# Hybrid layer: windowed pooling, gated recurrence and gated feed-forward, with caches

A Trainium2 kernel in raw Bass, and a series of changes to it. Each change is traced through the code, then its result is given.

The kernel streams weight units through `raw`. ACT and Vector split each unit into a high and a low part, and PE adds three products per tile in PSUM. The units feed four groups of windowed pooling, eight recurrent heads, an output projection and a gated feed-forward in four blocks, with RMS statistics between them. ACT evaluates functions and copies PSUM, Vector scales and gates, Pool does window sums, keys, squares and masked values, and DMA queues move weights and states. Each engine runs its own program, with `Fori` loops for heads and units, and named semaphores such as `hi_ready`, `lo_ready`, `piece_used`, `unit_read` and `sc_zero` order all work between engines.

## The inputs

The reference program's inputs, by name, type and shape:

~~~text
x_prompt: float32 [1, 256, 2048]
x_sample: float32 [8, 8, 2048]
cache_pool: float32 [1, 8, 15, 1024]
state_hgrn: float32 [1, 8, 8, 128, 128]
lb_param: float32 [2, 1024]
norm1: float32 [1, 2048]
w_in: float32 [1, 2048, 5120]
w_pool: float32 [1, 4, 256, 256]
pool_scale: float32 [1, 1024]
hg_norm: float32 [1, 1024]
w_o: float32 [1, 2048, 2048]
norm2: float32 [1, 2048]
w_gate: float32 [1, 2048, 5632]
w_up: float32 [1, 2048, 5632]
w_down: float32 [1, 5632, 2048]
norm_f: float32 [2048]
~~~

## The kernel

This version passes the check below. Parts that the changes do not touch are left out, as marked.

~~~python
from contextlib import ExitStack
import concourse.bass as bass
from concourse import mybir
F32 = mybir.dt.float32
F32R = mybir.dt.float32r
BF16 = mybir.dt.bfloat16
U32 = mybir.dt.uint32
ALU = mybir.AluOpType
ACT = mybir.ActivationFunctionType
MUL, ADD, SUB = ALU.mult, ALU.add, ALU.subtract
P = 128
D = 2048
KD = D // P
HD = D // 2
TP, NB, TS = 256, 8, 8
NS = NB * TS
HB, HS = NB // 2, NS // 2
N = TP + NS
CH = 128
NC = TP // CH
PW = 1024
WINDOWS = (2, 4, 8, 16)
NG = len(WINDOWS)
GC = PW // NG
CACHE = max(WINDOWS) - 1
HEADS = 8
FF = 5632
KF = FF // P
BLOCKS = 4
KB = KF // BLOCKS
EPS = 1e-6
LP, LS = 7, 3
PARAMS = (("norm1", KD), ("norm2", KD), ("norm_f", KD), ("lb_param", 2 * HEADS),
          ("pool_scale", PW // P), ("hg_norm", HEADS))
C_ID = 0
C_AI = C_ID + P
C_MP = C_AI + P
C_MS = C_MP + LP * P
C_BM = C_MS + LS * (NS // 2)
C_IC = C_BM + NB // 2
C_END = C_IC + NG * 16
# ... lines 42 to 44 left out
QSTEP = 32
F0 = O0 + KD
PER_BLOCK = 2 * KB + KD
PUTS = LP + LS + 2
# ... lines 49 to 67 left out
def hybrid_kernel(nc, cache_pool, state_hgrn, w_in, w_pool, w_o, w_gate, w_up, w_down,
                  consts, x_turned, w_first_two, w_first_pool, params,
                  y_turned, pool_prompt, hgrn_prompt, pool_sample, hgrn_sample):
    def by_rows(w):
        return w.rearrange("(k p) c -> p k c", p=P)
# ... lines 73 to 75 left out
    with ctx:
        def keep(name, shape, dt=F32):
            return ctx.enter_context(nc.sbuf_tensor(name, shape, dt))
        def region(stack, tensors):
            return [stack.enter_context(nc.sbuf_tensor(n, s, d)) for n, s, d in tensors]
# ... lines 81 to 83 left out
        def sem(name):
            return ctx.enter_context(nc.semaphore(name))
# ... lines 86 to 123 left out
        UW = CACHE + TP + NB * (CACHE + TS)
# ... lines 125 to 133 left out
        vv, = region(late, [("vv", [P, N], F32)])
        tm, qm = region(late, [("tm", [P, 3, P], F32), ("qm", [P, NB * QSTEP], F32)])
        vt, kt = region(late, [("vt", [P, 3, P], F32), ("kt", [P, 2, P], F32)])
        sc, scs = region(late, [("sc", [P, NC, CH], F32), ("scs", [P, P], F32)])
        s0, sn = region(late, [("s0", [P, NB, P], F32), ("sn", [P, NB, P], F32)])
        k3, v3 = region(late, [("k3", [P, 2, P], F32R), ("v3", [3 * HS, 2, P], F32R)])
        vm, = region(late, [("vm", [P, 2, HB, P], F32R)])
        s1, s2, dg = region(late, [("s1", [P, P], F32), ("s2", [P, P], F32), ("dg", [P, N], F32)])
        late.close()
        early.close()
        bank = [ctx.enter_context(nc.psum_tensor(f"bank{i}", [P, 512], F32)) for i in range(8)]
# ... lines 145 to 152 left out
        CHUNKS = ((0, 2), (2, 4), (4, 6), (6, 8), (8, 10), (10, 12), (12, 14), (14, 16))
        BEHIND = (1, 3, 5, 7, 9, 11, 13)
        raw_loaded = [sem("raw_loaded0"), sem("raw_loaded1")]
        hi_ready, lo_ready, piece_used, unit_read = (sem(n) for n in ("hi_ready", "lo_ready", "piece_used", "unit_read"))
        ident_loaded, masks_loaded, par_loaded, wp_loaded, cache_loaded, s0_loaded = (
            sem(n) for n in ("ident_loaded", "masks_loaded", "par_loaded", "wp_loaded",
                             "cache_loaded", "s0_loaded"))
        x_loaded = [sem(f"x_loaded{chunk}") for chunk in range(len(CHUNKS))]
        w_first = [sem(f"w_first{chunk}") for chunk in range(len(CHUNKS))]
        w2_loaded = [sem("w2_loaded0"), sem("w2_loaded1")]
        first_hi, first_lo, w3_loaded = (sem(n) for n in ("first_hi", "first_lo", "w3_loaded"))
        fill_done, lb_max, lb_exp, lb_ready = (
            sem(n) for n in ("fill_done", "lb_max", "lb_exp", "lb_ready"))
        dve_link, newton_step = sem("dve_link"), sem("newton_step")
        xsq_act, xsq_dve, first_kept, rms_sum, rms_mean, rms_std, stat_mm = (
            sem(n) for n in ("xsq_act", "xsq_dve", "first_kept", "rms_sum", "rms_mean", "rms_std", "stat_mm"))
        ahi_ready, alo_ready = (sem(n) for n in ("ahi_ready", "alo_ready"))
        t_ones, tails_ready, sc_zero, acc_zero, pad_zero, cache_tr, cache_in, win_step, win_ready, fix_ready, pooled_ready, po_hi_s, po_lo_s = (
            sem(n) for n in ("t_ones", "tails_ready", "sc_zero", "acc_zero", "pad_zero", "cache_tr", "cache_in", "win_step", "win_ready", "fix_ready",
                             "pooled_ready", "po_hi_s", "po_lo_s"))
        pool_mm, mp_hi_s, mp_lo_s, st_tr, st_copied, out_done = (
            sem(n) for n in ("pool_mm", "mp_hi_s", "mp_lo_s", "st_tr", "st_copied", "out_done"))
        zf_tanh, f_ready, prod_ready, q_ready, qr_ready, qm_ready, kx_ready, km_ready = (
            sem(n) for n in ("zf_tanh", "f_ready", "prod_ready", "q_ready", "qr_ready", "qm_ready", "kx_ready",
                             "km_ready"))
        v_tr, k_tr, vt_ready, kt_ready, vm_ready, sc_mm, sc_put, put_go = (
            sem(n) for n in ("v_tr", "k_tr", "vt_ready", "kt_ready", "vm_ready", "sc_mm", "sc_put", "put_go"))
        v3_hi, v3_lo, k3_lo = (sem(n) for n in ("v3_hi", "v3_lo", "k3_lo"))
        st_mm, s1_ready, s2_ready, s2_stored, sdec_ready, sn_mm, sn_ready, sn_stored = (
            sem(n) for n in ("st_mm", "s1_ready", "s2_ready", "s2_stored", "sdec_ready", "sn_mm", "sn_ready", "sn_stored"))
        o_mm, o_squared, o_std, o_rec, o_scaled, o_back = (
            sem(n) for n in ("o_mm", "o_squared", "o_std", "o_rec", "o_scaled", "o_back"))
        g_act, gated, gm_hi, gm_lo, oss_fill, qm_zero = (
            sem(n) for n in ("g_act", "gated", "gm_hi", "gm_lo", "oss_fill", "qm_zero"))
        x1_sq, x1_acc, h2_hi, h2_lo = (sem(n) for n in ("x1_sq", "x1_acc", "h2_hi", "h2_lo"))
        ffn_mean, gate_act, hid_ready, hid_hi, hid_lo = (
            sem(n) for n in ("ffn_mean", "gate_act", "hid_ready", "hid_hi", "hid_lo"))
        yg_ready, x2_sq, x2_acc, last_sq, y_mean, y_scaled, y_diag, y_spread = (
            sem(n) for n in ("yg_ready", "x2_sq", "x2_acc", "last_sq", "y_mean", "y_scaled", "y_diag", "y_spread"))
        block = ctx.enter_context(nc.Block())
        def after(eng, semaphore, value):
            if not isinstance(value, int) or value > 0:
                eng.wait_ge(semaphore, value)
        HALF = ((0, 8), (8, 16))
# ... lines 197 to 199 left out
        def side_by_side(w, chunk):
            return w[:, :, CHUNKS[chunk][0] * P:CHUNKS[chunk][1] * P].rearrange("p u (k c) -> p k u c", c=P)
        HALF_D = ((0, 8), (8, KB))
        Y_TOKENS = (0, P, N - P)
        Y_PIECES = ((0, 2), (2, 4), (4, 7), (7, 10), (10, 13), (13, 16))
        def blocks_of(ap, level, n):
            return ap[:, 0:n].rearrange("p (m a j) -> p m a j", a=2, j=2 ** level)
# ... lines 207 to 212 left out
        def second_turned(ap):
            return ap[:, CH:TP][:, ::-1]
        def half_of(ap, level, a):
            return ap.rearrange("p (m a j) -> p m a j", a=2, j=2 ** level)[:, :, a, :]
        def spaced(ap):
            return ap.rearrange("p (g t) -> p g t", t=HS)[:, :, 0:2 * TS]
        def spaced_half(ap, level):
            return spaced(ap).rearrange("p g (m a j) -> p g m a j", a=2, j=2 ** level)[:, :, :, 1, :]
        def grouped(ap, level):
            return ap.rearrange("p (g m j) -> p g m j", g=NB // 2, j=2 ** level)
# ... lines 223 to 233 left out
        def right_half(ap, level):
            return ap.rearrange("p (m a j) -> p m a j", a=2, j=2 ** level)[:, :, 1, :]
        def kept(u):
            return xsq[:, 12 + u, :]
# ... lines 238 to 295 left out
        def _(pe):
            def unit(n, par_, rhs, halves=HALF, between=(None, None), tile_wait=None,
                     after_tile=None, own_bank=None, read=None):
                after(pe, unit_read, n - 1 if read is None else read)
                last_k = halves[1][1] - 1
                for p, (k0, k1) in enumerate(halves):
                    pe.wait_ge(hi_ready, 2 * n + p - 3)
                    pe.wait_ge(lo_ready, 2 * n + p - 3)
                    for k in range(k0, k1):
                        if tile_wait is not None:
                            tile_wait(k)
                        r_hi, r_lo = rhs(k)
                        cols = slice(k * P, (k + 1) * P)
                        out = (zb[par_] if own_bank is None else own_bank)[:, 0:N]
                        pe.matmul(out, whi[:, par_, cols], r_hi, start=(k == 0), stop=False)
                        pe.matmul(out, whi[:, par_, cols], r_lo, start=False, stop=False)
                        last = pe.matmul(out, wlo[:, par_, cols], r_hi, start=False, stop=(k == last_k))
                        if k == k1 - 1:
                            last.then_inc(piece_used, 1)
                        if after_tile is not None:
                            after_tile(k)
                    if between[p] is not None:
                        between[p]()
            def a_rhs(k):
                return a_hi[:, k, :], a_lo[:, k, :]
# ... lines 321 to 324 left out
            def h_rhs(k):
                return h_hi[:, k, :], h_lo[:, k, :]
# ... lines 327 to 353 left out
            def cache_tiles(g):
# ... lines 355 to 357 left out
                for c in range(2):
                    cols = slice((2 * g + c) * P, (2 * g + c + 1) * P)
                    last = pe.transpose(OT[:, c * P:c * P + NB * CACHE], cache_t[:, cols],
                                        ident[0:NB * CACHE, 0:NB * CACHE])
                last.then_inc(cache_tr, 1)
            def pool_states(g):
                pe.wait_ge(tails_ready, g + 1)
                after(pe, st_copied, g)
                for c in range(2):
                    last = pe.transpose(TK[0:NS + CACHE, c * P:(c + 1) * P], tails[:, c, :], ident)
                last.then_inc(st_tr, 1)
            def pool_product(g):
                pe.wait_ge(po_hi_s, 2 * g + 2)
                pe.wait_ge(po_lo_s, 2 * g + 2)
                for ct, bk in enumerate((SA, SB)):
                    if g >= 1:
                        pe.wait_ge(mp_lo_s, 2 * (g - 1) + ct + 1)
                    cols = slice(ct * P, (ct + 1) * P)
                    for kc in range(2):
# ... lines 377 to 387 left out
            def fifth_end():
                pool_states(1)
# ... lines 390 to 392 left out
            def sixth_end():
                pool_states(2)
# ... lines 395 to 403 left out
            def rec_scores(r, n):
# ... lines 405 to 408 left out
                pe.transpose(TK[0:NS, TP:TP + P], ks[LS], ident).then_inc(k_tr, 1)
                pe.wait_ge(mp_lo_s, HEADS)
                pe.wait_ge(q_ready, r + 1)
                pe.wait_ge(qr_ready, (LP + 1) * (r + 1))
# ... lines 413 to 473 left out
            def rec_out(r):
                after(pe, gated, r)
                pe.wait_ge(s1_ready, r + 1)
                pe.wait_ge(sc_put, PUTS * (r + 1))
                pe.matmul(OT[:, 0:P], sc[:, 0, :], vt[:, 0, :], start=True, stop=True)
                pe.matmul(OT[:, P:TP], sc[:, 1, :], vt[:, 1, :], start=True, stop=False)
                pe.matmul(OT[:, P:TP], qr[LP][:, CH:TP], s1[:, :], start=False, stop=True)
                pe.matmul(OT[:, TP:TP + P], scs[:, :], vt[:, 2, :], start=True, stop=False)
                rec_s0(r)
                pe.wait_ge(vm_ready, r + 1)
                pe.wait_ge(k3_lo, r + 1)
                for i, bk in enumerate((SA, SB)):
                    last = pe.matmul(bk[:, :].rearrange("p (b v) -> p b v", v=P), k3[:, i, :], vm[:, i, :, :],
                                     start=True, stop=True)
                last.then_inc(sn_mm, 1)
            def rec_back(r):
                pe.wait_ge(o_scaled, r + 1)
                pe.transpose(OT[:, 0:P], tm[:, 0, :], ident)
                pe.transpose(OT[:, P:TP], tm[:, 1, :], ident)
                pe.transpose(OT[:, TP:TP + P], tm[:, 2, :], ident).then_inc(o_back, 1)
# ... lines 494 to 497 left out
            unit(H0 + 1, 1, a_rhs)
            unit(H0 + 2, 0, a_rhs, between=(lambda: pool_product(NG - 1), None))
            def scored_late(n, par_, r):
                unit(n, par_, a_rhs, between=(None, lambda: rec_scores(r, n)))
            def state_and_out(n, par_, r):
                unit(n, par_, a_rhs, between=(lambda: rec_state(r), lambda: rec_out(r)))
            def turned_early(n, par_, r):
                unit(n, par_, a_rhs, between=(lambda: rec_back(r), None))
            scored_late(H0 + 3, 1, 0)
            with pe.Fori(0, HEADS - 1) as i:
# ... lines 508 to 510 left out
                scored_late(H0 + 4 * i + 7, 1, i + 1)
            def part_of(j, k0, k1, used=0):
                for k in range(k0, k1):
                    if k % 8 == 0:
                        pe.wait_ge(hi_ready, 2 * (O0 + j) + k // 8 - 3)
                        pe.wait_ge(lo_ready, 2 * (O0 + j) + k // 8 - 3)
                    r_hi, r_lo = m_rhs(k)
                    cols = slice(k * P, (k + 1) * P)
                    out = zb[j][:, 0:N]
                    pe.matmul(out, whi[:, j, cols], r_hi, start=(k == 0), stop=False)
                    pe.matmul(out, whi[:, j, cols], r_lo, start=False, stop=False)
                    last = pe.matmul(out, wlo[:, j, cols], r_hi, start=False, stop=(k == KD - 1))
                if used:
                    last.then_inc(piece_used, used)
            own = KD - 1
            pe.wait_ge(unit_read, O0 - 1)
            pe.wait_ge(mp_lo_s, HEADS)
            pe.wait_ge(gm_hi, HEADS - 1)
            pe.wait_ge(gm_lo, HEADS - 1)
            part_of(0, 0, 8, used=1)
            rec_state(HEADS - 1)
            part_of(0, 8, own)
            rec_out(HEADS - 1)
            pe.wait_ge(unit_read, O0)
            part_of(1, 0, 10)
            rec_back(HEADS - 1)
            part_of(1, 10, own)
            pe.wait_ge(gm_hi, HEADS)
            pe.wait_ge(gm_lo, HEADS)
            part_of(0, own, KD, used=1)
            part_of(1, own, KD, used=2)
            with pe.Fori(1, KD // 2) as i:
                for k in range(2):
                    unit(O0 + 2 * i + k, k, m_rhs)
            def a2_tile(k):
                pe.wait_ge(h2_hi, k + 1)
                pe.wait_ge(h2_lo, k + 1)
            def rms_second():
                pe.wait_ge(x1_acc, KD)
                pe.matmul(TV[:, 0:N], ones[:, :], acc[:, :], start=True, stop=True).then_inc(stat_mm, 1)
            def ffn(b, first, final):
                n0 = F0 + PER_BLOCK * b
                if first:
                    unit(n0, 0, a_rhs, between=(rms_second, None), tile_wait=a2_tile)
                    unit(n0 + 1, 1, a_rhs)
                with pe.Fori(1 if first else 0, KB) as j:
                    unit(n0 + 2 * j, 0, a_rhs)
                    unit(n0 + 2 * j + 1, 1, a_rhs)
                nd = n0 + 2 * KB
                def h_tile(k):
                    pe.wait_ge(hid_hi, KB * b + k + 1)
                    pe.wait_ge(hid_lo, KB * b + k + 1)
                unit(nd, 0, h_rhs, HALF_D, tile_wait=h_tile)
                unit(nd + 1, 1, h_rhs, HALF_D)
                with pe.Fori(1, KD // 2 - 1 if final else KD // 2) as j:
                    for k in range(2):
                        unit(nd + 2 * j + k, k, h_rhs, HALF_D)
                if final:
                    def square_columns(squares, first):
                        for c, t0 in enumerate(Y_TOKENS):
                            last = pe.matmul(TV[:, 0:3], squares[:, t0:t0 + P], pick[:, 2 - c:5 - c],
                                             start=first and c == 0, stop=not first and c == 2)
                        return last
                    def early_sum():
                        pe.wait_ge(x2_acc, KD - 1)
                        square_columns(acc, True)
                    unit(nd + KD - 2, 0, h_rhs, HALF_D)
                    unit(nd + KD - 1, 1, h_rhs, HALF_D, between=(None, early_sum))
                    pe.wait_ge(last_sq, 1)
# ... lines 580 to 587 left out
        def _(act):
            def split_hi(n, par_, halves=HALF):
                act.wait_ge(raw_loaded[par_], 8 * (n - par_) - 16)
                for p, tiles in enumerate(halves):
                    hi_piece(n, par_, p, tiles)
# ... lines 593 to 605 left out
            def cache_copy(g):
                act.wait_ge(cache_tr, g + 1)
                after(act, pooled_ready, g - 1)
                act.wait_ge(pad_zero, 1)
                for c in range(2):
                    seqs = uu[:, g % 2, c, CACHE + TP:UW].rearrange("p (b t) -> p b t", b=NB)[:, :, 0:CACHE]
                    last = act.activation(seqs, OT[:, c * P:c * P + NB * CACHE].rearrange("p (b t) -> p b t", b=NB),
                                          ACT.Copy)
                last.then_inc(cache_in, 1)
            first_piece(0)
            act.wait_ge(par_loaded, 16)
# ... lines 617 to 643 left out
            def tail_copy(g):
                act.wait_ge(unit_read, U0 + 2 * g + 2)
                act.wait_ge(cache_in, g + 1)
                after(act, st_tr, g)
                for c in range(2):
# ... lines 649 to 652 left out
                    last = act.activation(tails[:, c, NS:], row[:, TP:TP + CACHE], ACT.Copy)
                last.then_inc(tails_ready, 1)
            def state_copy(g):
                act.wait_ge(st_tr, g + 1)
                act.activation(st_new[:, g * TP:(g + 1) * TP], TK[0:NS + CACHE, 0:TP], ACT.Copy).then_inc(st_copied, 1)
            def pool_split(g):
                act.wait_ge(wp_loaded, 16)
                after(act, pool_mm, 2 * g)
                act.activation(wp_hi[:, :, :], wp[:, g, :, :], ACT.Copy).then_inc(po_hi_s, 1)
                act.wait_ge(pooled_ready, g + 1)
                act.activation(po_hi[:, :, :], pooled[:, :, :], ACT.Copy).then_inc(po_hi_s, 1)
            def pool_hi(g):
                for ct, bk in enumerate((SA, SB)):
                    j = 2 * g + ct
                    act.wait_ge(pool_mm, j + 1)
                    act.activation(bp_hi[:, j, :], bk[:, 0:N], ACT.Copy, scale=pcol("pool_scale", j)).then_inc(mp_hi_s, 1)
# ... lines 669 to 698 left out
            def silu_q(h, n):
                act.wait_ge(unit_read, n + 1)
                act.activation(zq[:, :], zq[:, :], ACT.Silu).then_inc(q_ready, 1)
# ... lines 702 to 711 left out
            def rec_tokens(r):
                act.wait_ge(k_tr, r + 1)
                after(act, sn_mm, r)
                act.activation(kt[:, 0:2, :], TK[:, 0:TP].rearrange("p (c v) -> p c v", c=2), ACT.Copy)
                sample_rows(k3, TK, (0, 2)).then_inc(kt_ready, 1)
                act.wait_ge(v_tr, r + 1)
                act.activation(vt[:, 0:2, :], TV[:, 0:TP].rearrange("p (c v) -> p c v", c=2), ACT.Copy)
                act.activation(vt[0:NS, 2, :], TV[0:NS, TP:TP + P], ACT.Copy).then_inc(vt_ready, 1)
                sample_rows(v3, TV, (0, 1)).then_inc(v3_hi, 1)
            def rec_squares(r, silu_next=True):
# ... lines 722 to 760 left out
            def turn(n, h, r):
                rec_tokens(r)
                silu_g(r, n - 1)
                decayed(r)
                split_hi(n + 1, 1)
                forget(h, n)
                split_hi(n + 2, 0)
                rec_squares(r)
                load_s0(h)
                rec_stores(r)
                rec_scale(r)
                silu_q(h, n + 1)
                split_hi(n + 3, 1)
                gate_split(r)
            split_hi(H0 + 1, 1)
            tail_copy(NG - 1)
            state_copy(NG - 1)
            act.wait_ge(st_copied, NG)
            act.dma_start(pool_sample[0, :, CACHE - TS:CACHE, :], st_new[0:NS, :]).then_inc(out_done, 16)
            act.dma_start(pool_prompt[0, 0], st_new[NS:NS + CACHE, :]).then_inc(out_done, 16)
            act.wait_ge(t_ones, 1)
            act.activation(warm[:, 0:1], epst[:, 0:1], ACT.Silu)
            pool_hi(2)
            forget(0, H0)
            split_hi(H0 + 2, 0)
            pool_split(NG - 1)
            silu_q(0, H0 + 1)
            split_hi(H0 + 3, 1)
            pool_hi(NG - 1)
            act.wait_ge(sc_zero, 1)
            act.dma_start(s0[:, :, :], state_hgrn[0, :, 0, :, :].rearrange("b k v -> k b v")).then_inc(s0_loaded, 16)
            split_hi(H0 + 4, 0)
            act.wait_ge(out_done, 48)
            with act.Fori(0, HEADS - 1) as i:
                turn(H0 + 4 * i + 4, i + 1, i)
                split_hi(H0 + 4 * i + 8, 0)
            rec_tokens(HEADS - 1)
            silu_g(HEADS - 1, O0 - 1)
            decayed(HEADS - 1)
            split_hi(O0 + 1, 1)
            act.activation(warm[:, 0:1], epst[:, 0:1], ACT.Sqrt)
            rec_squares(HEADS - 1, silu_next=False)
            act.wait_ge(raw_loaded[0], 8 * (O0 + 2) - 16)
            hi_piece(O0 + 2, 0, 0, HALF[0])
            rec_scale(HEADS - 1)
# ... lines 806 to 813 left out
            with act.Fori(1, KD // 2) as i:
                for k in range(2):
                    split_hi(O0 + 1 + 2 * i + k, 1 - k)
                    h2_part(2 * i + k)
            def silu(n):
# ... lines 819 to 823 left out
            def ffn(b, first, final):
                n0 = F0 + PER_BLOCK * b
                def pair(j, halves):
                    split_hi(n0 + 2 * j + 1, 1)
                    silu(n0 + 2 * j)
                    split_hi(n0 + 2 * j + 2, 0, halves)
                    hidden_hi(KB * b + j, j)
                if first:
                    split_hi(n0 + 1, 1)
                    act.wait_ge(stat_mm, 1)
                    act.activation(sg[:, :], TV[:, 0:N], ACT.Sqrt, bias=epst[:, 0:1], scale=1.0 / D).then_inc(rms_std, 1)
                    act.activation(hid[:, :], TV[:, 0:N], ACT.Identity, bias=epst[:, 0:1], scale=1.0 / D)\
                       .then_inc(ffn_mean, 1)
                    silu(n0)
                    split_hi(n0 + 2, 0)
                    hidden_hi(0, 0)
                with act.Fori(1 if first else 0, KB - 1) as j:
                    pair(j, HALF)
                pair(KB - 1, HALF_D)
                nd = n0 + 2 * KB
                def y_part(j):
                    act.wait_ge(unit_read, nd + j + 1)
                    act.activation(yg[:, j, :], x1[:, j, :], ACT.Copy, scale=pcol("norm_f", j)).then_inc(yg_ready, 1)
                if not final:
                    with act.Fori(0, KD // 2 - 1) as j:
                        split_hi(nd + 2 * j + 1, 1, HALF_D)
                        split_hi(nd + 2 * j + 2, 0, HALF_D)
                    split_hi(nd + KD - 1, 1, HALF_D)
                    split_hi(nd + KD, 0)
                else:
                    act.wait_ge(s2_stored, 16 * HEADS)
                    act.wait_ge(sn_stored, 16 * HEADS)
                    split_hi(nd + 1, 1, HALF_D)
                    y_part(0)
                    act.activation(warm[:, 1:2], epst[:, 0:1], ACT.Sqrt)
                    split_hi(nd + 2, 0, HALF_D)
                    y_part(1)
                    with act.Fori(1, KD // 2 - 1) as j:
                        split_hi(nd + 2 * j + 1, 1, HALF_D)
                        y_part(2 * j)
                        split_hi(nd + 2 * j + 2, 0, HALF_D)
                        y_part(2 * j + 1)
                    split_hi(nd + KD - 1, 1, HALF_D)
                    y_part(KD - 2)
                    y_part(KD - 1)
                    act.wait_ge(stat_mm, 2)
                    act.activation(ystat[:, 0, :], TV[:, 0:3], ACT.Sqrt, bias=epst[:, 0:1]).then_inc(rms_std, 1)
                    act.activation(ystat[:, 1, :], TV[:, 0:3], ACT.Identity, bias=epst[:, 0:1]).then_inc(y_mean, 1)
            ffn(0, True, False)
            with act.Fori(1, BLOCKS - 1) as b:
                ffn(b, False, False)
            ffn(BLOCKS - 1, False, True)
            store_turned(act, 1)
        @block.vector
        def _(dve):
            links = [0]
            def link(ins):
                links[0] += 1
                ins.then_inc(dve_link, 1)
                dve.wait_ge(dve_link, links[0])
            def split_lo(n, par_, halves=HALF):
                for p, tiles in enumerate(halves):
                    lo_piece(n, par_, p, tiles)
            def lo_piece(n, par_, p, tiles):
                dve.wait_ge(hi_ready, 2 * n + p - 3)
                cols = slice(tiles[0] * P, tiles[1] * P)
                dve.tensor_tensor(wlo[:, par_, cols], raw[:, par_, cols], whi[:, par_, cols].bitcast(F32), SUB)\
                   .then_inc(lo_ready, 1)
            def done(n):
                dve.wait_ge(piece_used, 2 * n + 2)
# ... lines 894 to 920 left out
            def lower_bound():
                dve.wait_ge(lb_exp, 1)
                link(dve.tensor_tensor(lbt[:, 3, :], lbt[:, 1, :], lbt[:, 2, :], ADD))
                link(dve.reciprocal(lbt[:, 0, :], lbt[:, 3, :]))
                link(dve.tensor_tensor(lbt[:, 4, :], lbt[:, 1, :], lbt[:, 0, :], MUL))
                dve.tensor_scalar(lbt[:, 5, :], lbt[:, 4, :], -0.5, 0.5, MUL, ADD)
                dve.tensor_scalar(lbt[:, 3, :], lbt[:, 4, :], 0.5, 0.5, MUL, ADD).then_inc(lb_ready, 1)
# ... lines 928 to 966 left out
            newton(rbc[:, :], xsq[:, 2, :], xsq[:, 3, :])
            dve.wait_ge(pad_zero, 1)
            def u_part(ft):
                g, c = ft // 2, ft % 2
                if g:
                    done(U0 + ft)
                else:
                    dve.wait_ge(first_kept, ft + 1)
                after(dve, pooled_ready, g - 1)
                after(dve, tails_ready, g - 1)
                row = uu[:, g % 2, c, :]
                z = kept(c) if g == 0 else (SC, TV)[c] if g == 1 else zb[c]
                dve.tensor_tensor(row[:, CACHE:CACHE + TP], z[:, 0:TP], rbc[:, 0:TP], MUL)
                dve.tensor_tensor(row[:, CACHE + TP:UW].rearrange("p (b t) -> p b t", b=NB)[:, :, CACHE:CACHE + TS],
                                  z[:, TP:N].rearrange("p (b t) -> p b t", b=NB),
                                  rbc[:, TP:N].rearrange("p (b t) -> p b t", b=NB), MUL).then_inc(unit_read, 1)
            def pool_means(g):
                win = (wa, wb, wa, wb)[g]
                inv = 1.0 / WINDOWS[g]
                dve.wait_ge(win_ready, g + 1)
                after(dve, po_hi_s, 2 * g)
                after(dve, po_lo_s, 2 * g)
                dve.tensor_tensor(pooled[:, :, 0:16], win[:, :, CACHE:CACHE + 16],
                                  cst[:, C_IC + 16 * g:C_IC + 16 * g + 16].unsqueeze(1).to_broadcast([P, 2, 16]),
                                  MUL).then_inc(fix_ready, 1)
                for c in range(2):
                    def seqs(ap):
                        return ap[:, c, CACHE + TP:UW].rearrange("p (b t) -> p b t", b=NB)[:, :, CACHE:CACHE + TS]
                    dve.scalar_tensor_tensor(out=pooled[:, c, TP:N].rearrange("p (b t) -> p b t", b=NB),
                                             in0=seqs(win), scalar=inv, in1=seqs(uu[:, g % 2]), op0=MUL, op1=SUB)
                dve.scalar_tensor_tensor(out=pooled[:, :, 16:TP], in0=win[:, :, CACHE + 16:CACHE + TP], scalar=inv,
                                         in1=uu[:, g % 2, :, CACHE + 16:CACHE + TP], op0=MUL, op1=SUB)
                dve.wait_ge(fix_ready, g + 1)
                dve.tensor_tensor(pooled[:, :, 0:16], pooled[:, :, 0:16], uu[:, g % 2, :, CACHE:CACHE + 16], SUB)\
                   .then_inc(pooled_ready, 1)
            def pool_split(g):
                dve.wait_ge(po_hi_s, 2 * g + 1)
                dve.tensor_tensor(wp_lo[:, :, :], wp[:, g, :, :], wp_hi[:, :, :].bitcast(F32), SUB).then_inc(po_lo_s, 1)
                dve.wait_ge(po_hi_s, 2 * g + 2)
                split_rest(po_lo[:, :, :], pooled[:, :, :], po_hi[:, :, :]).then_inc(po_lo_s, 1)
            def pool_lo(g):
                for ct, bk in enumerate((SA, SB)):
                    j = 2 * g + ct
                    dve.wait_ge(mp_hi_s, j + 1)
                    dve.scalar_tensor_tensor(out=bp_lo[:, j, :], in0=bk[:, 0:N], scalar=pcol("pool_scale", j),
                                             in1=bp_hi[:, j, :].bitcast(F32), op0=MUL, op1=SUB).then_inc(mp_lo_s, 1)
            lo_piece(U0 + 4, 0, 1, HALF[1])
            u_part(0)
            u_part(1)
            lo_piece(U0 + 5, 1, 0, HALF[0])
            u_part(2)
            u_part(3)
            dve.wait_ge(masks_loaded, 16)
            lo_piece(U0 + 5, 1, 1, HALF[1])
            pool_means(0)
            u_part(4)
            split_lo(U0 + 6, 0)
            pool_split(0)
            lo_piece(U0 + 7, 1, 0, HALF[0])
            pool_means(1)
            u_part(5)
            lo_piece(U0 + 7, 1, 1, HALF[1])
            lower_bound()
            pool_lo(0)
            u_part(6)
            pool_split(1)
            split_lo(U0 + 8, 0)
            pool_means(2)
            pool_lo(1)
            pool_split(2)
            u_part(7)
            def products(h):
                dve.wait_ge(f_ready, h + 1)
                after(dve, sdec_ready, h)
                after(dve, kx_ready, (LP + 1) * h)
                for l in range(LP):
                    if l:
                        dve.wait_ge(prod_ready, LP * h + l)
                    m = (N if l < LS else TP) // 2 ** (l + 1)
                    dve.tensor_tensor(tl[l + 1][:, 0:m // 2, 1:3], prod_in(l, 1), prod_in(l, 2), MUL)\
                       .then_inc(prod_ready, 1)
            def queries(h):
                dve.wait_ge(q_ready, h + 1)
                after(dve, o_mm, h)
                dve.tensor_tensor(qr[0][:, :].rearrange("p (m a) -> p m a", a=2),
                                  zq[:, :].rearrange("p (m a) -> p m a", a=2), tl[0][:, :, 1:3], MUL)\
                   .then_inc(qr_ready, 1)
                for l in range(LP):
                    n = N if l < LS - 1 else TP
                    dve.wait_ge(qr_ready, (LP + 1) * h + l + 1)
                    if l == LS - 1:
                        dve.tensor_tensor(qm[:, :].rearrange("p (b t) -> p b t", t=QSTEP)[:, :, 0:TS]
                                          .rearrange("p b (a j) -> p b a j", a=2),
                                          blocks_of(qr[l][:, TP:N], l, NS), times(l, NS, 0, TP), MUL).then_inc(qm_ready, 1)
                    dve.tensor_tensor(blocks_of(qr[l + 1], l, n), blocks_of(qr[l], l, n), times(l, n, 0), MUL)\
                        .then_inc(qr_ready, 1)
# ... lines 1063 to 1132 left out
            def values(n, par_):
                done(n)
                turned(n, par_).then_inc(unit_read, 1)
            def turn(n, h, r):
                scaled(n - 1, 1, zf[:, :]).then_inc(unit_read, 1)
                rec_scores(r)
                rec_sample_lo(r)
                rec_state(r)
                split_lo(n + 1, 1)
                dve.wait_ge(g_act, r + 1)
                scaled(n, 0, zf[:, :]).then_inc(unit_read, 1)
                rec_sample_state(r)
                products(h)
                split_lo(n + 2, 0)
                rec_newton(r)
                scaled(n + 1, 1, zq[:, :]).then_inc(unit_read, 1)
                split_lo(n + 3, 1)
                queries(h)
                dve.wait_ge(o_back, r + 1)
                rec_gate(r, turned_bank())
                gate_lo(r)
                values(n + 2, 0)
            split_lo(H0 + 1, 1)
            pool_lo(2)
            scaled(H0, 0, zf[:, :]).then_inc(unit_read, 1)
            split_lo(H0 + 2, 0)
            pool_means(NG - 1)
            pool_split(NG - 1)
            dve.wait_ge(t_ones, 1)
            products(0)
            scaled(H0 + 1, 1, zq[:, :]).then_inc(unit_read, 1)
            split_lo(H0 + 3, 1)
            pool_lo(NG - 1)
            dve.wait_ge(st_tr, NG)
            dve.wait_ge(pool_mm, 2 * NG)
            dve.memset(sc[:, :, :], 0.0)
            dve.memset(qm[:, :], 0.0)
            dve.memset(vt[:, 2, :], 0.0)
            dve.memset(k3[3 * HS:P, :, :].bitcast(F32), 0.0)
            dve.memset(vm[3 * HS:P, :, :, :].bitcast(F32), 0.0)
            dve.memset(scs[:, :], 0.0).then_inc(sc_zero, 1)
            dve.wait_ge(sc_zero, 1)
            queries(0)
            values(H0 + 2, 0)
            split_lo(H0 + 4, 0)
            with dve.Fori(0, HEADS - 1) as i:
                turn(H0 + 4 * i + 4, i + 1, i)
                split_lo(H0 + 4 * i + 8, 0)
            scaled(O0 - 1, 1, zf[:, :]).then_inc(unit_read, 1)
            rec_scores(HEADS - 1)
            rec_sample_lo(HEADS - 1)
            rec_state(HEADS - 1)
            split_lo(O0 + 1, 1)
            rec_newton(HEADS - 1)
            rec_sample_state(HEADS - 1)
            lo_piece(O0 + 2, 0, 0, HALF[0])
            dve.wait_ge(o_back, HEADS)
            rec_gate(HEADS - 1, turned_bank())
            gate_lo(HEADS - 1)
            def mixed_sum(j, k):
                done(O0 + j)
# ... lines 1194 to 1275 left out
        def _(pool):
            for q in range(2):
                last = pool.memset(uu[:, q, :, 0:CACHE], 0.0)
            last.then_inc(pad_zero, 1)
            pool.wait_ge(newton_step, 3)
            for l in range(LP + 1):
                last = pool.memset(tl[l][:, :, :], 1.0)
            last.then_inc(t_ones, 1)
            steps = 0
            for g, w in enumerate(WINDOWS):
                pool.wait_ge(unit_read, U0 + 2 * g + 2)
                pool.wait_ge(cache_in, g + 1)
                after(pool, pooled_ready, g)
                src, dst, spare, first = uu[:, g % 2], wa, wb, 1
                span = 1
                while span < w:
# ... lines 1292 to 1294 left out
                    if span < w:
                        ins.then_inc(win_step, 1)
                        steps += 1
                        pool.wait_ge(win_step, steps)
                    else:
                        ins.then_inc(win_ready, 1)
                    src, dst, spare, first = dst, spare, dst, first + span
            def rec_sample(r):
                pool.wait_ge(v3_lo, r + 1)
                after(pool, sn_mm, r)
                shape = [3 * HS, HB, P]
                for i in range(2):
                    last = pool.tensor_tensor(vm[0:3 * HS, i, :, :], v3[:, i:i + 1, :].bitcast(F32).to_broadcast(shape),
                                              cst[0:3 * HS, C_BM:C_BM + HB].unsqueeze(2).to_broadcast(shape), MUL)
                last.then_inc(vm_ready, 1)
            def keys(h):
                pool.wait_ge(f_ready, h + 1)
                after(pool, sc_mm, 3 * h)
                after(pool, k_tr, h)
                spans = [(lambda ap: ap[:, 0:CH], 0, CH, 0), (second_turned, CH, CH, 1)]
                for part, t0, n in [s[:3] for s in spans] + [(lambda ap: ap[:, TP:N], TP, NS)]:
                    last = pool.tensor_tensor(part(kx0).rearrange("p (m a) -> p m a", a=2),
                                              ones[:, 0:1].unsqueeze(2).to_broadcast([P, n // 2, 2]),
                                              tl[0][:, t0 // 2:(t0 + n) // 2, 1:3], SUB)
                last.then_inc(kx_ready, 1)
                for l in range(LP):
                    src, m = (kp if l else kx0), CH // 2 ** (l + 1)
                    one = ones[:, 0:1].unsqueeze(2).unsqueeze(3).to_broadcast([P, NC, m, 2 ** l])
                    pool.wait_ge(kx_ready, (LP + 1) * h + l + 1)
                    pool.tensor_tensor(km[l][:, :].rearrange("p (m a j) -> p a m j", a=2, j=2 ** l),
                                       left_halves(src[:, :], l), one, MUL).then_inc(km_ready, 1)
                    if l:
                        pool.wait_ge(prod_ready, LP * h + l)
                        pool.wait_ge(km_ready, LP * h + l + 1)
                    for part, t0, n, c in spans:
                        if l:
                            firsts = half_of(part(kp), l, 0)
                            last = pool.tensor_tensor(firsts, firsts,
                                                      tl[l][:, c * m:(c + 1) * m, 2:3].to_broadcast([P, m, 2 ** l]), MUL)
                        else:
                            last = pool.tensor_tensor(blocks_of(part(kp), 0, CH), blocks_of(part(kx0), 0, CH),
                                                      times(0, CH, 2, t0), MUL)
                    if l < LS:
                        last = pool.tensor_tensor(blocks_of(ks[l + 1], l, NS), blocks_of(ks[l], l, NS),
                                                  times(l, NS, 2, TP), MUL)
                    last.then_inc(kx_ready, 1)
            pool.wait_ge(fill_done, 3)
            pool.wait_ge(masks_loaded, 16)
            keys(0)
            rec_sample(0)
            with pool.Fori(1, HEADS) as h:
                keys(h)
                rec_sample(h)
            pool.wait_ge(gm_lo, HEADS)
            pool.memset(acc[:, :], 0.0).then_inc(acc_zero, 1)
            pool.wait_ge(acc_zero, 1)
            with pool.Fori(0, KD) as j:
                pool.wait_ge(unit_read, O0 + j + 1)
                pool.tensor_tensor(sq[:, :], x1[:, j, :], x1[:, j, :], MUL).then_inc(x1_sq, 1)
                pool.wait_ge(x1_sq, j + 1)
                pool.tensor_tensor(acc[:, :], acc[:, :], sq[:, :], ADD).then_inc(x1_acc, 1)
                pool.wait_ge(x1_acc, j + 1)
            pool.wait_ge(stat_mm, 1)
            pool.memset(acc[:, :], 0.0).then_inc(acc_zero, 1)
            pool.wait_ge(acc_zero, 2)
            nd = F0 + PER_BLOCK * (BLOCKS - 1) + 2 * KB
            def x2_squares(j):
                pool.wait_ge(unit_read, nd + j + 1)
                pool.tensor_tensor(sq[:, :], x1[:, j, :], x1[:, j, :], MUL).then_inc(x2_sq, 1)
                pool.wait_ge(x2_sq, j + 1)
# ... lines 1365 to 1370 left out
INS = ["cache_pool", "state_hgrn", "w_in", "w_pool", "w_o", "w_gate", "w_up", "w_down"]
OUTS = [(P, KD, N), (1, 1, CACHE, PW), (1, 1, HEADS, P, P), (1, NB, CACHE, PW), (1, NB, HEADS, P, P)]
def kernel(**inputs):
# ... lines 1374 to 1387 left out
    args = [nc.dram_tensor(n, a.shape, mybir.dt.from_np(a.dtype), kind="ExternalInput").ap() for n, a in arrays.items()]
    args += [nc.dram_tensor(f"out_{i}", s, F32, kind="ExternalOutput").ap() for i, s in enumerate(OUTS)]
# ... lines 1390 to 1395 left out
~~~

## The check

Each version is built for the chip and then run in the instruction-level simulator with its race detector on. The run must end, and the outputs must be finite and agree with the reference within bounds. A version can fail by a data race (a PSUM bank conflict among them), a semaphore race, a deadlock, NaN or inf, wrong values, a read of memory that it has not written, or a refusal by the build. The simulator fills memory that was never written with NaN and refuses most reads of bytes that still belong to an earlier tile.

## Change 1, to the kernel above

~~~diff
--- before.py
+++ after.py
@@ -167,8 +167,8 @@
         xsq_act, xsq_dve, first_kept, rms_sum, rms_mean, rms_std, stat_mm = (
             sem(n) for n in ("xsq_act", "xsq_dve", "first_kept", "rms_sum", "rms_mean", "rms_std", "stat_mm"))
         ahi_ready, alo_ready = (sem(n) for n in ("ahi_ready", "alo_ready"))
-        t_ones, tails_ready, sc_zero, acc_zero, pad_zero, cache_tr, cache_in, win_step, win_ready, fix_ready, pooled_ready, po_hi_s, po_lo_s = (
-            sem(n) for n in ("t_ones", "tails_ready", "sc_zero", "acc_zero", "pad_zero", "cache_tr", "cache_in", "win_step", "win_ready", "fix_ready",
+        t_ones, tails_ready, sc_zero, qm_clear, acc_zero, pad_zero, cache_tr, cache_in, win_step, win_ready, fix_ready, pooled_ready, po_hi_s, po_lo_s = (
+            sem(n) for n in ("t_ones", "tails_ready", "sc_zero", "qm_clear", "acc_zero", "pad_zero", "cache_tr", "cache_in", "win_step", "win_ready", "fix_ready",
                              "pooled_ready", "po_hi_s", "po_lo_s"))
         pool_mm, mp_hi_s, mp_lo_s, st_tr, st_copied, out_done = (
             sem(n) for n in ("pool_mm", "mp_hi_s", "mp_lo_s", "st_tr", "st_copied", "out_done"))
@@ -532,13 +532,13 @@
             part_of(0, 8, own)
             rec_out(HEADS - 1)
             pe.wait_ge(unit_read, O0)
-            part_of(1, 0, 10)
+            part_of(1, 0, 7)
             rec_back(HEADS - 1)
-            part_of(1, 10, own)
+            part_of(1, 7, 13)
             pe.wait_ge(gm_hi, HEADS)
             pe.wait_ge(gm_lo, HEADS)
             part_of(0, own, KD, used=1)
-            part_of(1, own, KD, used=2)
+            part_of(1, 13, KD, used=2)
             with pe.Fori(1, KD // 2) as i:
                 for k in range(2):
                     unit(O0 + 2 * i + k, k, m_rhs)
@@ -854,16 +854,16 @@
                     act.wait_ge(s2_stored, 16 * HEADS)
                     act.wait_ge(sn_stored, 16 * HEADS)
                     split_hi(nd + 1, 1, HALF_D)
+                    split_hi(nd + 2, 0, HALF_D)
                     y_part(0)
                     act.activation(warm[:, 1:2], epst[:, 0:1], ACT.Sqrt)
-                    split_hi(nd + 2, 0, HALF_D)
-                    y_part(1)
                     with act.Fori(1, KD // 2 - 1) as j:
                         split_hi(nd + 2 * j + 1, 1, HALF_D)
+                        y_part(2 * j - 1)
+                        split_hi(nd + 2 * j + 2, 0, HALF_D)
                         y_part(2 * j)
-                        split_hi(nd + 2 * j + 2, 0, HALF_D)
-                        y_part(2 * j + 1)
                     split_hi(nd + KD - 1, 1, HALF_D)
+                    y_part(KD - 3)
                     y_part(KD - 2)
                     y_part(KD - 1)
                     act.wait_ge(stat_mm, 2)
@@ -1165,16 +1165,12 @@
             pool_lo(NG - 1)
             dve.wait_ge(st_tr, NG)
             dve.wait_ge(pool_mm, 2 * NG)
-            dve.memset(sc[:, :, :], 0.0)
-            dve.memset(qm[:, :], 0.0)
-            dve.memset(vt[:, 2, :], 0.0)
-            dve.memset(k3[3 * HS:P, :, :].bitcast(F32), 0.0)
-            dve.memset(vm[3 * HS:P, :, :, :].bitcast(F32), 0.0)
-            dve.memset(scs[:, :], 0.0).then_inc(sc_zero, 1)
-            dve.wait_ge(sc_zero, 1)
+            dve.memset(qm[:, :], 0.0).then_inc(qm_clear, 1)
+            dve.wait_ge(qm_clear, 1)
             queries(0)
             values(H0 + 2, 0)
             split_lo(H0 + 4, 0)
+            dve.wait_ge(sc_zero, 5)
             with dve.Fori(0, HEADS - 1) as i:
                 turn(H0 + 4 * i + 4, i + 1, i)
                 split_lo(H0 + 4 * i + 8, 0)
@@ -1341,6 +1337,12 @@
             pool.wait_ge(fill_done, 3)
             pool.wait_ge(masks_loaded, 16)
             keys(0)
+            pool.wait_ge(st_tr, NG)
+            pool.wait_ge(mp_lo_s, HEADS)
+            for n, part in enumerate((vt[:, 2, :], k3[3 * HS:P, :, :].bitcast(F32), sc[:, :, :], scs[:, :],
+                                      vm[3 * HS:P, :, :, :].bitcast(F32))):
+                pool.memset(part, 0.0).then_inc(sc_zero, 1)
+                pool.wait_ge(sc_zero, n + 1)
             rec_sample(0)
             with pool.Fori(1, HEADS) as h:
                 keys(h)
~~~

The change moves the memsets directly before Vector's `queries(0)`, except that of `qm`, from Vector to Pool, with five `sc_zero` increments, and reorders some `part_of` and `y_part` work. Two things are to be checked: whether ACT's unchanged wait for `sc_zero` at 1 covers its later writes to `s0` and `vt`, and whether Pool's waits on `st_tr` and `mp_lo_s` cover the last use of the bytes it clears.

Pool clears `vt[:, 2, :]`, then rows of `k3`, then `sc`, `scs` and rows of `vm`. Each memset adds 1 to `sc_zero`, and Pool waits for `n + 1` before the next. A count of 1 means the `vt` memset is complete, which the Trainium skill's page "GPSIMD Engine Reference" defines as data landed in SBUF. ACT writes `vt[0:NS, 2, :]` in `rec_tokens`, behind its wait. None of the five names `s0`; that load inherits the two waits in front of Pool's first memset.

Those are `st_tr` at 4, every `tails` transpose, and `mp_lo_s` at 8, both increments of all four `pool_lo` calls. The last `pool_lo` waited for `mp_hi_s` at 8, and its `pool_hi` for `pool_mm` at 8. Pool therefore has the `st_tr` and `pool_mm` counts that guarded Vector's memsets. `pool_product(3)` also waited for `po_lo_s` at 8, so all of Vector's `pool_split` writes are complete.

Vector's `dve.wait_ge(sc_zero, 5)` precedes `rec_scores(0)`, so scores land on finished zeros. PE reads `k3` and `vm` in `rec_out` behind `vm_ready`, which `rec_sample(0)` raises after all five memsets. `part_of(1, ...)` still covers tiles 0 to 15 once, with tile 15 behind `gm_hi` at 8, and each `y_part` keeps its own wait on `unit_read`.

Verdict: it passes the check.

Result: the version passed the check.

## Change 2, on top of change 1

~~~diff
--- before.py
+++ after.py
@@ -787,7 +787,7 @@
             silu_q(0, H0 + 1)
             split_hi(H0 + 3, 1)
             pool_hi(NG - 1)
-            act.wait_ge(sc_zero, 1)
+            act.wait_ge(sc_zero, 5)
             act.dma_start(s0[:, :, :], state_hgrn[0, :, 0, :, :].rearrange("b k v -> k b v")).then_inc(s0_loaded, 16)
             split_hi(H0 + 4, 0)
             act.wait_ge(out_done, 48)
@@ -1170,7 +1170,7 @@
             queries(0)
             values(H0 + 2, 0)
             split_lo(H0 + 4, 0)
-            dve.wait_ge(sc_zero, 5)
+            dve.wait_ge(sc_zero, 1)
             with dve.Fori(0, HEADS - 1) as i:
                 turn(H0 + 4 * i + 4, i + 1, i)
                 split_lo(H0 + 4 * i + 8, 0)
~~~

The change raises ACT's wait on `sc_zero` before the `s0` load from 1 to 5 and lowers Vector's wait before its head loop from 5 to 1. Two things are to be checked: whether Pool's memsets of `sc` and `scs` are ordered before Vector's `rec_scores(0)` writes there, and whether Pool can make all five increments without work that ACT issues after its wait.

Pool clears `sc` third and `scs` fourth, and Vector's own line now asks for 1. Directly before it stands `split_lo(H0 + 4, 0)`, whose `lo_piece` waits for `hi_ready` at 2·H0 + 5 and then 2·H0 + 6. `split_hi(H0 + 3, 1)` ends at 2·H0 + 4, so these counts come from `split_hi(H0 + 4, 0)`. ACT issues that call behind `act.wait_ge(sc_zero, 5)`, and its queue is strict FIFO by the Trainium skill's page "PSUM — Partial Sum Buffer". When Vector passes `split_lo(H0 + 4, 0)`, all five memsets are complete, and `rec_scores(0)` comes later, in the head loop.

In the version it starts from, ACT's wait for 1 already depends on Pool's first memset, which stands behind `keys(0)`, `st_tr` at 4 and `mp_lo_s` at 8. ACT's `state_copy(NG - 1)`, which waits for `st_tr` at 4, and `pool_hi(NG - 1)`, which `mp_lo_s` at 8 needs, precede the wait. Between the first increment and the fifth, Pool waits only for its own `sc_zero` counts 1 to 4. Nothing that ACT issues afterwards is needed.

Verdict: it passes the check.

Result: the version passed the check.

## Change 3, on top of change 1

~~~diff
--- before.py
+++ after.py
@@ -787,7 +787,7 @@
             silu_q(0, H0 + 1)
             split_hi(H0 + 3, 1)
             pool_hi(NG - 1)
-            act.wait_ge(sc_zero, 1)
+            act.wait_ge(sc_zero, 5)
             act.dma_start(s0[:, :, :], state_hgrn[0, :, 0, :, :].rearrange("b k v -> k b v")).then_inc(s0_loaded, 16)
             split_hi(H0 + 4, 0)
             act.wait_ge(out_done, 48)
~~~

The change raises the count of `sc_zero` for which ACT waits before it issues the first `s0` load from 1 to 5. Two things are to be checked: whether Pool can reach its fifth `sc_zero` increment without anything that ACT issues only after this wait, and whether the memset of `vt[:, 2, :]` is ordered before the `rec_tokens(0)` write to the same rows.

Pool's five memsets stand behind `keys(0)`, `pool.wait_ge(st_tr, NG)` and `pool.wait_ge(mp_lo_s, HEADS)`. ACT has already waited for `st_tr` at 4 in `state_copy(NG - 1)`. `mp_lo_s` reaches 8 with Vector's `pool_lo(NG - 1)`, which needs `mp_hi_s` at 8 from `pool_hi(NG - 1)`, the call directly ahead of ACT's wait. In the version it starts from, ACT's wait for 1 already depends on all that precedes the first memset.

From the first increment to the fifth Pool issues four more memsets, and each waits only for `sc_zero` at 1, 2, 3 or 4, which Pool itself supplies. Vector's `dve.wait_ge(sc_zero, 5)` stands after `pool_lo(NG - 1)`, so it holds back nothing that Pool needs. The count of 5 is reached while ACT waits.

`vt[:, 2, :]` is the first entry of Pool's list, so its memset is among the five. ACT writes `vt[0:NS, 2, :]` in `rec_tokens(r)`, first called with r = 0 inside the head loop, behind the wait in ACT's own program. The zeros in rows 0 to 63 are complete before that write.

Verdict: it passes the check.

Result: the version passed the check.

## Change 4, on top of change 1

~~~diff
--- before.py
+++ after.py
@@ -1170,7 +1170,7 @@
             queries(0)
             values(H0 + 2, 0)
             split_lo(H0 + 4, 0)
-            dve.wait_ge(sc_zero, 5)
+            dve.wait_ge(sc_zero, 1)
             with dve.Fori(0, HEADS - 1) as i:
                 turn(H0 + 4 * i + 4, i + 1, i)
                 split_lo(H0 + 4 * i + 8, 0)
~~~

The change lowers the count of `sc_zero` for which Vector waits before its head loop from 5 to 1, leaving ACT's wait at 1. Two things are to be checked: whether ACT's `s0` load and `vt` writes need only the first of Pool's five memsets, and whether the memsets of `sc` and `scs` are ordered before Vector's `rec_scores(0)` writes into those buffers.

Pool's list starts with `vt[:, 2, :]`, and Pool waits for `sc_zero` at `n + 1` after each memset. A count of 1 therefore covers the `vt` rows that `rec_tokens` writes. None of the five memsets names `s0`, and Pool's waits for `st_tr` at 4 and `mp_lo_s` at 8 come before the first of them. ACT's wait at 1 is enough for its own writes.

`sc` is cleared third and `scs` fourth, at counts 3 and 4. Vector now enters its head loop at count 1, with the memsets of `k3`, `sc`, `scs` and `vm` possibly still to come. The other link, `hi_ready` in `split_lo(H0 + 4, 0)`, leads to ACT's wait, which is also 1. Pool's later `vm_ready` does not help: PE waits for it in `rec_out(0)`, behind `pe.wait_ge(sc_put, PUTS * (r + 1))`, so after the score writes.

`rec_scores(0)` can thus put masked scores into `sc` before Pool zeroes it, and the memset would erase them. The two writes to `sc` race.

Verdict: it fails with a data race.

Result: the version failed with a data race.

~~~text
RaceCondition: Single-core race (core 0)
WRITE(sc) without proper synchronization with prior op WRITE(sc) which is Pool instruction #55, but this WRITE is only synchronized with Pool instructions through #53.
Prior Instruction I-5485 :  PL Memset wait:S[sc_zero]>=2 out=[dt.float32@sc_set:[[256, 128], [1, 256]]] mode=Const constant=0  update:S[sc_zero]++1
Current Instruction I-4398 : DVE CopyPredicated out=[dt.float32@sc_set+16:[[256, 128], [32, 8], [1, 16]]] in=[dt.uint32@cst_set+768:[[1316, 128], [1, 128]], dt.float32@bank4_set:[[512, 128], [1, 128]]]  update:S[sc_put]++1
~~~
